# A change to a kernel

A Trainium2 kernel in raw Bass. Each change is traced through the code before it is run; then its result is given, and at the end why.

## The inputs

From the reference program:

~~~python
D_MODEL = 1024
BATCH = 1
SEQ = 256
DEPTH = 1
DEC_BATCH = 8
DEC_SEQ = 1
PAST_LEN = 2048
PAGE_SIZE = 128
N_META = 16
RET_HEADS = 4
RET_DK = 128
RET_DV = 256
RET_QK = RET_HEADS * RET_DK
RET_V = RET_HEADS * RET_DV
CHUNK = 128
LEAD_PAD = (-N_META) % CHUNK
ROPE_BASE = 10000.0
POOL_WINDOWS = (2, 4, 8, 16)
POOL_GROUPS = 4
POOL_GROUP_DIM = D_MODEL // 8
POOL_WIDTH = POOL_GROUPS * POOL_GROUP_DIM
POOL_BUF = max(POOL_WINDOWS) - 1
N_EXPERTS = 32
TOP_K = 4
D_FF = D_MODEL
SWIGLU_LIMIT = 7.0
SWIGLU_ALPHA = 1.702
MOE_BLOCK = 128
EPS = 1e-6
IN_WIDTHS = (RET_QK, RET_QK, RET_V, RET_V, POOL_WIDTH, D_MODEL, D_MODEL)
IN_TOTAL = sum(IN_WIDTHS)
IN_SPLITS = tuple(int(s) for s in np.cumsum(IN_WIDTHS)[:-1])
kernel_name = "gated_retention_pool_moe_step"
_drawn_inputs = setup_inputs
def setup_inputs(seed: int = 0) -> dict:
    key = jax.random.key(seed)
    ks = jax.random.split(key, 24)
    f32 = jnp.float32
    nrm = lambda k, shape, s: jax.random.normal(k, shape, f32) * s
    return {
        "x_prompt": nrm(ks[0], (BATCH, SEQ, D_MODEL), 1.0),
        "x_sample": nrm(ks[1], (DEC_BATCH, DEC_SEQ, D_MODEL), 1.0),
        "state_ret": nrm(ks[2], (DEPTH, DEC_BATCH, RET_HEADS, RET_DK, RET_DV), 0.5),
        "state_pool": nrm(ks[3], (DEPTH, DEC_BATCH, POOL_BUF, POOL_WIDTH), 1.0),
        "meta_tokens": nrm(ks[4], (N_META, D_MODEL), 1.0),
        "norm_mix": 1.0 + nrm(ks[5], (DEPTH, D_MODEL), 0.05),
        "w_in": nrm(ks[6], (DEPTH, D_MODEL, IN_TOTAL), D_MODEL ** -0.5),
        "ret_gn": 1.0 + nrm(ks[7], (DEPTH, RET_V), 0.05),
        "pool_w": nrm(ks[8], (DEPTH, POOL_GROUPS, POOL_GROUP_DIM, POOL_GROUP_DIM), POOL_GROUP_DIM ** -0.5),
        "pool_scale": 1.0 + nrm(ks[9], (DEPTH, POOL_WIDTH), 0.05),
        "w_ret_branch": nrm(ks[10], (DEPTH, RET_V, D_MODEL), RET_V ** -0.5),
        "w_pool_branch": nrm(ks[11], (DEPTH, POOL_WIDTH, D_MODEL), POOL_WIDTH ** -0.5),
        "w_out": nrm(ks[12], (DEPTH, D_MODEL, D_MODEL), D_MODEL ** -0.5),
        "norm_ffn": 1.0 + nrm(ks[13], (DEPTH, D_MODEL), 0.05),
        "w_router": nrm(ks[14], (DEPTH, D_MODEL, N_EXPERTS), D_MODEL ** -0.5),
        "b_router": nrm(ks[15], (DEPTH, N_EXPERTS), 0.01),
        "w_gate_up": nrm(ks[16], (DEPTH, N_EXPERTS, D_MODEL, 2 * D_FF), D_MODEL ** -0.5),
        "b_gate_up": nrm(ks[17], (DEPTH, N_EXPERTS, 2 * D_FF), 0.02),
        "w_down": nrm(ks[18], (DEPTH, N_EXPERTS, D_FF, D_MODEL), D_FF ** -0.5),
        "b_down": nrm(ks[19], (DEPTH, N_EXPERTS, D_MODEL), 0.02),
        "norm_final": 1.0 + nrm(ks[20], (D_MODEL,), 0.05),
    }
def setup_inputs(seed=0):
    import zlib
    import numpy as np
    out = dict(_drawn_inputs(seed))
    spreads = {}
    factors = {'b_gate_up': 5.648, 'b_down': 6.54}
    for name, (base, spread) in spreads.items():
        noise = np.random.default_rng([zlib.crc32(name.encode()), seed]).standard_normal(out[name].shape)
        drawn = base * np.exp(spread * noise) if base else spread * noise
        out[name] = __import__('jax').numpy.asarray(drawn.astype(out[name].dtype))
    for name, factor in factors.items():
        out[name] = (out[name] * factor).astype(out[name].dtype)
    return out
~~~

## The kernel

This version passes the check below. Parts that the changes do not touch are left out, as marked.

~~~python
from contextlib import ExitStack
import numpy as np
import concourse.bass as bass
from concourse import mybir
F32 = mybir.dt.float32
F32R = mybir.dt.float32r
I32 = mybir.dt.int32
U32 = mybir.dt.uint32
ALU = mybir.AluOpType
ACT = mybir.ActivationFunctionType
AX = mybir.AxisListType
P = 128
D = 1024
KD = D // P
NPR, NS, NM = 256, 8, 16
NT = NPR + NS
NA = NT + NM
H, DK, DV = 4, 128, 256
PG = 4
WINDOWS = (2, 4, 8, 16)
PBUF = 15
NE = 32
TOPK = 4
CAP = 64
NPASS = -(-NT // CAP)
NPAIR = NE // 2
ALPHA, LIMIT = 1.702, 7.0
EPS = 1e-6
PAST = 2048
FAR = 4096.0
SLOT = 2048
RING = 12
STAGE = 2
ORDER = ([(0, "gu", k) for k in range(8)] + [(1, "gu", k) for k in range(2)] + [(0, "dn", k) for k in range(4)]
         + [(1, "gu", k) for k in range(2, 8)] + [(1, "dn", k) for k in range(4)])
NCH = len(ORDER)
def ends_banks(i):
    return ORDER[i][1:] == ("gu", KD - 1)
COUNTED = [i for i in range(NCH) if not ends_banks(i)]
V0, K0, Q0, P0, G0, GA0, GB0 = 0, 8, 12, 16, 20, 28, 36
PROJ = [*range(8, 16), *range(4, 8), *range(0, 4), *range(24, 28), *range(16, 24), *range(28, 36), *range(36, 44)]
N_IN = len(PROJ)
T_POOL, T_YB, T_YA, T_OUT, T_END = 44, 48, 56, 64, 72
AUX_BANKS = {}
AUX_AFTER = {n: [] for n in range(-1, T_END)}
def _aux(after, name, banks):
    AUX_BANKS[name] = banks
    AUX_AFTER[after].append(name)
# ... lines 49 to 66 left out
AUX = [a for n in range(-1, T_END) for a in AUX_AFTER[n]]
AUX_AT = {a: i for i, a in enumerate(AUX)}
def bank_owner(i):
    last = 0
    for j in range(i):
        if set(AUX_BANKS[AUX[j]]) & set(AUX_BANKS[AUX[i]]):
            last = j + 1
    return last
CHUNKS = ([("in", n) for n in range(0, N_IN, 2)] + [("pb", c) for c in range(2)]
          + [("ret", c) for c in range(4)] + [("out", c) for c in range(4)])
MIX_SLOTS = 4
C_PB = N_IN // 2
C_RET, C_OUT = C_PB + 2, C_PB + 6
def last_tile(i):
    kind, c = CHUNKS[i]
    return {"in": c + 1, "pb": T_YB + 4 * c + 3, "ret": T_YA + 2 * c + 1, "out": T_OUT + 2 * c + 1}[kind]
ROOT_AFTER = {21: 0, 23: 1, 35: 2}
CONST = {}
# ... lines 85 to 90 left out
N_CONST = _o + (-_o) % 4
def constants():
    c = np.zeros((P, N_CONST), np.float32)
    def put(name, v):
        o, w = CONST[name]
        c[:, o:o + w] = v
# ... lines 97 to 120 left out
def log_decay():
    return np.log1p(-np.exp2(np.float32(-5.0) - np.arange(H, dtype=np.float32))).astype(np.float32)
CHUNK_DEC = [float(np.exp(np.float32(P) * g)) for g in log_decay()]
STEP_DEC = [float(np.exp(g)) for g in log_decay()]
def build(nc, ins, outs):
# ... lines 126 to 128 left out
    with ExitStack() as ctx:
        def sem(name):
            return ctx.enter_context(nc.semaphore(name))
        mixer_only = ExitStack()
        def sb(name, n, dt=F32, where=ctx):
            return where.enter_context(nc.sbuf_tensor(name, [P, n], dt))
        def msb(name, n):
            return sb(name, n, F32, mixer_only)
        ring = sb("ring", RING * SLOT)
        def slot(s):
            return ring[:, s * SLOT:(s + 1) * SLOT]
        early = [4 * SLOT]
        def in_ring(n):
            o = early[0]
            early[0] += n
            assert early[0] <= 8 * SLOT
            return ring[:, o:o + n]
# ... lines 146 to 157 left out
        def const(name):
            o, w = CONST[name]
            return consts[:, o:o + w]
# ... lines 161 to 166 left out
        norm_mix, gn_w, pool_scale, norm_ffn = (params[:, a:b] for a, b in ((0, 8), (8, 16), (16, 20), (20, 28)))
# ... lines 168 to 172 left out
        sumsq, rms, rstd = small[:, 40:43], small[:, 44:47], small[:, 48:51]
# ... lines 174 to 211 left out
        squares = qk[:, D:2 * D]
        z_sq = rs[:, 0:D]
        mixer_only.close()
        stage_hi = [sb(f"stage_hi{i}", SLOT, F32R) for i in range(STAGE)]
        stage_lo = [sb(f"stage_lo{i}", SLOT, F32R) for i in range(STAGE)]
        xe = sb("xe", KD * P).rearrange("p (k c) -> p k c", k=KD)
        x_parts = sb("x_parts", KD * 2 * P, F32R).rearrange("p (k j s c) -> p k j s c", k=KD, j=2, s=2)
        act_parts = sb("act_parts", KD * P, F32R).rearrange("p (k s c) -> p k s c", k=KD, s=2)
# ... lines 220 to 224 left out
        g_T = sb("g_T", 2 * NT).rearrange("p (j t) -> p j t", j=2)
        w_final = xe.rearrange("p k c -> p (k c)")
        out_sq = h_raw[:, 0:D]
        psum = ctx.enter_context(nc.psum_tensor("psum", [P, 8, 512], F32))
        def banks(a, n=1):
            return psum[:, a:a + n].rearrange("p b c -> p (b c)")
# ... lines 231 to 235 left out
        expert_in = [sem(f"expert_in{s}") for s in range(RING)]
# ... lines 237 to 252 left out
                             "place_ready"))
        dve_step, act_step, pool_step = sem("dve_step"), sem("act_step"), sem("pool_step")
        dve_loop = sem("dve_loop")
        chunk_used, split_hi, split_lo = sem("chunk_used"), sem("split_hi"), sem("split_lo")
        one_hot_ready, gated_ready, gathered, xe_dve, xe_act, x_hi, x_lo = (
            sem(n) for n in ("one_hot_ready", "gated_ready", "gathered", "xe_dve", "xe_act", "x_hi", "x_lo"))
        gu_done, raw_ready, hidden_turned, hidden_took, gate_clipped, silu_ready, act_ready = (
            sem(n) for n in ("gu_done", "raw_ready", "hidden_turned", "hidden_took", "gate_clipped", "silu_ready",
                             "act_ready"))
# ... lines 262 to 266 left out
        class Steps:
            def __init__(self, eng, s):
                self.eng, self.s, self.n, self.base = eng, s, 0, 0
            def __call__(self, ins):
                self.n += 1
                ins.then_inc(self.s, 1)
                return ins
            def wait(self):
                self.eng.wait_ge(self.s, self.n + self.base)
        def wait_taken(eng, n):
            if n < T_YB:
                eng.wait_ge(act_took, n + 1)
            elif n < T_OUT:
                eng.wait_ge(dve_took, n - T_YB + 1)
            else:
                eng.wait_ge(act_took, T_YB + n - T_OUT + 1)
        TILES = ((0, P), (P, P), (2 * P, NS))
        gu_w = ins["w_gate_up"].rearrange("l e (k p) f -> (l e) p k f", p=P)
        dn_w = ins["w_down"].rearrange("l e (k p) f -> (l e) p k f", p=P)
        def wait_used(eng, it, i):
            if i < 0:
                it, i = it - 1, i + NCH
            if ends_banks(i):
                eng.wait_ge(gu_done, 4 * (2 * it + ORDER[i][0]) + 4)
            else:
                eng.wait_ge(chunk_used, len(COUNTED) * it + COUNTED.index(i) + 1 + STAGE)
        def load_chunk(sp, p, i):
            j, part, k = ORDER[i]
            e, s = 2 * p + j, i % RING
            if part == "gu":
                src = gu_w[bass.ds(e, 1), :, k, :].rearrange("a p f -> p (a f)")
                sp.dma_start(slot(s), src).then_inc(expert_in[s], 16)
            else:
                src = dn_w[bass.ds(e, 1), :, 2 * k:2 * k + 2, :].rearrange("a p k f -> p (a k) f")
                sp.dma_start(slot(s).rearrange("p (k f) -> p k f", k=2), src).then_inc(expert_in[s], 16)
        block = ctx.enter_context(nc.Block())
        @block.sync
        def _(sp):
# ... lines 305 to 343 left out
            for s in range(MIX_SLOTS):
                sp.wait_ge(tile_done, last_tile(len(CHUNKS) - MIX_SLOTS + s) + 1)
                load_chunk(sp, 0, 8 + s)
            def pair(it, p, first=0):
                for i in range(first, NCH):
                    sp.wait_ge(split_lo, NCH * it + i + 1 - RING)
                    load_chunk(sp, p, i)
            pair(0, 0, RING)
            with sp.Fori(1, NPAIR) as p:
# ... lines 353 to 356 left out
                with sp.If(pairs > r * NPAIR):
                    with sp.Fori(0, NPAIR) as p:
                        pair(r * NPAIR + p, p)
            sp.wait_ge(split_lo, NCH * pairs)
            sp.dma_start(w_final, ins["norm_final"].rearrange("(a d) -> a d", a=1).broadcast_to([P, D])).then_inc(
                final_in, 16)
            for t, (c0, n) in enumerate(TILES):
# ... lines 364 to 372 left out
        def _(pool):
            step = Steps(pool, pool_step)
            nc.gpsimd.memset(tok[0:64, 2, :], 0.0).then_inc(cleared, 1)
            nc.gpsimd.dma_start(consts[:, :], ins["consts"]).then_inc(consts_in, 16)
            for o, name, n in ((0, "norm_mix", 8), (8, "ret_gn", 8), (16, "pool_scale", 4), (20, "norm_ffn", 8)):
                pool.dma_start(rows[o:o + n, 0:P], ins[name].rearrange("l (a p) -> (l a) p", p=P)).then_inc(rows_in, 16)
# ... lines 379 to 385 left out
            pool.dma_start(w_router, ins["w_router"].rearrange("l (k p) e -> p (l k) e", p=P)).then_inc(misc_in, 16)
            pool.dma_start(b_router[:, :], ins["b_router"].broadcast_to([P, NE])).then_inc(misc_in, 16)
            pool.dma_start(pool_sample[0, :, 0:PBUF - 1, :], state_pool[0, :, 1:PBUF, :]).then_inc(stored, 16)
            def only_k(b):
                if b >= 2:
                    pool.wait_ge(aux_done, AUX_AT[("outer", b - 2)] + 1)
                nc.gpsimd.tensor_scalar(k_only[0:NS, b % 2].rearrange("p h d -> p (h d)"), k_sm[0:NS, :],
                                        ident[0:NS, b:b + 1], None, ALU.mult).then_inc(k_only_ready, 1)
            def decay_state(b):
                pool.wait_ge(state_in[b % 4], 16 * (b // 4 + 1))
                for h in range(H):
                    last = nc.gpsimd.tensor_scalar(state_s[:, b % 4, h], state_s[:, b % 4, h], STEP_DEC[h], None,
                                                   ALU.mult)
                last.then_inc(state_decayed, 1)
# ... lines 400 to 402 left out
            for g, w in enumerate(WINDOWS):
# ... lines 404 to 418 left out
                nc.gpsimd.tensor_tensor(pooled[:, g, NPR:NT], hist_sum[:, g], p_s[:, g],
                                        ALU.subtract).then_inc(pooled_ready, 1)
            pool.wait_ge(aux_took, AUX_AT[("k", 3)] + 1)
            only_k(0)
# ... lines 423 to 439 left out
            pool.dma_start(pool_sample[0, :, PBUF - 1, :], p_rows[32:32 + NS, :]).then_inc(stored, 16)
            nc.gpsimd.memset(route[:, :, :, :], 0.0).then_inc(zeroed, 1)
            nc.gpsimd.memset(top_f[:, :, :], float(NE)).then_inc(zeroed, 1)
            pool.wait_ge(h_T_ready, KD)
            pool.wait_ge(chosen_ready, 1)
            nc.gpsimd.memset(g_T[:, :, :], 0.0).then_inc(chunk_used, STAGE)
            nc.gpsimd.memset(out_sb[:, :, :], 0.0).then_inc(out_ready, 4)
            pool.wait_ge(out_ready, 4)
            pool.dma_start(out_sb[0:NE, 0, :], ins["b_down"].rearrange("l e d -> (l e) d")).then_inc(bias_in, 16)
        @block.tensor
        def _(pe):
# ... lines 451 to 525 left out
            def read_state(b):
                pe.wait_ge(aux_took, AUX_AT[("outer", b)] + 1)
                for h in range(H):
                    for v in range(2):
                        m = 2 * h + v
                        last = mm(psum[:, 3, m * NS + b:m * NS + b + 1], state_s[:, b % 4, h, v * P:(v + 1) * P],
                                  q_s[:, h, b:b + 1], start=True, stop=True)
                last.then_inc(outer_read, 1)
# ... lines 534 to 550 left out
            for n in range(T_END):
# ... lines 552 to 559 left out
                elif n < T_YB:
# ... lines 561 to 564 left out
                    pe.wait_ge(pooled_ready, g + 1)
                    mm(o[:, 0:NT], pool_w[:, g], pooled[:, g], start=True, stop=True).then_inc(tile_done, 1)
                    continue
                elif n < T_YA:
# ... lines 569 to 630 left out
            last.then_inc(placed, 1)
            pe.wait_ge(gated_ready, 1)
            for t, (c0, n) in enumerate(TILES):
                last = pe.transpose(psum[0:NE, 3, c0:c0 + n], gates[0:n, t], ident[0:n, 0:n])
            last.then_inc(gates_turned, 1)
            def scatter(it):
                pe.wait_ge(out_ready, 4 * it + 4)
                pe.wait_ge(g_T_ready, 2 * it + 2)
                for d in range(KD):
                    if d >= 2:
                        pe.wait_ge(y_added, KD * it + d - 1)
                    for j in range(2):
                        last = mm(psum[:, 6 + d % 2, 0:NT], out_sb[:, j, d * P:(d + 1) * P], g_T[:, j], start=j == 0,
                                  stop=j == 1)
                    last.then_inc(scattered, 1)
            def chunk(it, i):
                j, part, k = ORDER[i]
                hi, lo = stage_hi[i % STAGE], stage_lo[i % STAGE]
                pe.wait_ge(split_lo, NCH * it + i + 1)
                if part == "gu":
                    x = x_parts[:, k, j].rearrange("p s c -> p (s c)")
                    if k == 0 and j == 0:
                        pe.wait_ge(x_lo, it + 1)
                    for n in range(4):
                        mm(psum[:, n], x, hi[:, n * 512:(n + 1) * 512], start=k == 0, stop=False)
                        last = mm(psum[:, n], x, lo[:, n * 512:(n + 1) * 512], start=False, stop=k == KD - 1)
                        if ends_banks(i):
                            last.then_inc(gu_done, 1)
                    if not ends_banks(i):
                        last.then_inc(chunk_used, 1)
                else:
                    if k == 0:
                        pe.wait_ge(act_ready, 2 * it + j + 1)
                        if j == 1:
                            pe.wait_ge(g_T_ready, 2 * it + 4)
                    for f in (2 * k, 2 * k + 1):
                        x = act_parts[:, f].rearrange("p s c -> p (s c)")
                        for n in range(2):
                            c = (f % 2) * D + n * 512
                            mm(psum[:, 4 + n], x, hi[:, c:c + 512], start=f == 0, stop=False)
                            last = mm(psum[:, 4 + n], x, lo[:, c:c + 512], start=False, stop=f == KD - 1)
                    last.then_inc(chunk_used, 1)
            def turn_hidden(it, j):
                e = 2 * it + j
                if j == 0:
                    pe.wait_ge(y_added, KD * it + KD)
                for m in range(16):
                    if m % 4 == 0:
                        pe.wait_ge(raw_ready, 4 * e + 1 + m // 4)
                    last = mm(psum[:, 6 + m // 8, (m % 8) * CAP:(m % 8 + 1) * CAP], h_raw[:, m * P:(m + 1) * P],
                              const("twin"), start=True, stop=True)
                    if m % 8 == 7:
                        last.then_inc(hidden_turned, 1)
            def pair(it):
                pe.wait_ge(one_hot_ready, it + 1)
                pe.wait_ge(out_ready, 4 * it + 4)
                for k in range(KD):
                    for t, (_, n) in enumerate(TILES):
                        last = mm(psum[:, 4 + k // 4, (k % 4) * P:(k % 4 + 1) * P], normed[0:n, t, k * P:(k + 1) * P],
                                  one_hot[0:n, t].rearrange("p j c -> p (j c)"), start=t == 0, stop=t == 2)
                last.then_inc(gathered, 1)
                scatter(it)
                for i in range(NCH):
                    if ORDER[i] == (1, "gu", 0):
                        turn_hidden(it, 0)
                    if ORDER[i] == (1, "dn", 0):
                        turn_hidden(it, 1)
                        pe.wait_ge(gated_ready, it + 2)
                        pe.wait_ge(out_ready, 4 * it + 6)
                        for j in range(2):
                            for t, (c0, n) in enumerate(TILES):
                                last = pe.transpose(psum[:, 4 + j, c0:c0 + n],
                                                    gated[0:n, t, j].rearrange("p s c -> p (s c)"), ident[0:n, 0:n])
                        last.then_inc(gates_turned, 1)
                    chunk(it, i)
            pe.wait_ge(pairs_ready, 1)
            pe.wait_ge(bias_in, 16)
            pe.wait_ge(h_T_ready, KD)
# ... lines 709 to 713 left out
            scatter(pairs)
            pe.wait_ge(y_added, KD * pairs + KD)
            for t, (c0, n) in enumerate(TILES):
                for d in range(KD):
# ... lines 718 to 720 left out
        def _(act_e):
            step = Steps(act_e, act_step)
            A = nc.scalar.activation
# ... lines 724 to 728 left out
            for t, n in enumerate((P, P, 48)):
                A(rms[0:n, t:t + 1], sumsq[0:n, t:t + 1], ACT.Sqrt, bias=const("eps")[0:n], scale=1.0 / D).then_inc(
                    rms_done, 1)
            act_e.wait_ge(params_ready, 2)
            for k in range(KD):
                act_e.wait_ge(x_turned, k + 1)
                A(u_T[:, k, 0:NT], psum[:, 4 + k % 4, 0:NT], ACT.Copy, scale=norm_mix[:, k:k + 1]).then_inc(u_ready, 1)
                A(u_T[:, k, NT:NA], psum[:, 4 + k % 4, 288:304], ACT.Copy, scale=norm_mix[:, k:k + 1]).then_inc(
                    u_ready, 1)
            for n in range(T_YB):
# ... lines 739 to 776 left out
            for n in range(T_OUT, T_END):
                act_e.wait_ge(tile_done, n + 1)
                nc.scalar.copy(u_T[:, n - T_OUT, 0:NT], psum[:, n % 3, 0:NT]).then_inc(act_took, 1)
            act_e.wait_ge(ret_out, 16)
            for t, (_, n) in enumerate(TILES):
                act_e.wait_ge(h_ready, t + 1)
                A(z_sq[0:n], tok[0:n, t], ACT.Square, accum_out=sumsq[0:n, t:t + 1]).then_inc(sq_done, 1)
                act_e.wait_ge(sq_done, t + 1)
            for t, (_, n) in enumerate(TILES):
                A(rms[0:n, t:t + 1], sumsq[0:n, t:t + 1], ACT.Sqrt, bias=const("eps")[0:n], scale=1.0 / D).then_inc(
                    rms_done, 1)
            for k in range(KD):
                act_e.wait_ge(xn_turned, k + 1)
                A(xn_T[:, k], psum[:, 1 + k % 2, 0:NT], ACT.Copy, scale=norm_ffn[:, k:k + 1]).then_inc(xn_T_ready, 1)
            act_e.wait_ge(neg_ready, 1)
            act_e.wait_ge(zeroed, 2)
            for t, (_, n) in enumerate(TILES):
                A(expd[0:n, t], logits[0:n, t], ACT.Exp, bias=neg_top[0:n, t:t + 1]).then_inc(exp_ready, 1)
            for k in range(KD):
                act_e.wait_ge(h_turned, k + 1)
                nc.scalar.copy(y_T[:, k], psum[:, 6 + k % 2, 0:NT]).then_inc(h_T_ready, 1)
            act_e.wait_ge(gates_turned, 1)
            act_e.wait_ge(chunk_used, STAGE)
            nc.scalar.copy(g_T[0:NE, 0], psum[0:NE, 3, 0:NT]).then_inc(g_T_ready, 2)
            def split(it, i):
                act_e.wait_ge(expert_in[i % RING], 16 * (2 * it + i // RING + 1))
                wait_used(act_e, it, i - STAGE)
                nc.scalar.copy(stage_hi[i % STAGE][:, :], slot(i % RING)).then_inc(split_hi, 1)
            def take_hidden(it, j):
                e = 2 * it + j
                for n in range(4):
                    act_e.wait_ge(gu_done, 4 * e + n + 1)
                    nc.scalar.copy(h_raw[:, n * 512:(n + 1) * 512], psum[:, n]).then_inc(raw_ready, 1)
            def take_down(it, j):
                wait_used(act_e, it, ORDER.index((j, "dn", 3)))
                for n in range(2):
                    nc.scalar.copy(out_sb[:, j, n * 512:(n + 1) * 512], psum[:, 4 + n]).then_inc(out_ready, 1)
            def silu(it, j):
                act_e.wait_ge(gate_clipped, 2 * it + j + 1)
                A(hs[:, :, :], hg[:, :, :], ACT.Silu, scale=ALPHA).then_inc(silu_ready, 1)
            def pair(it):
                split(it, 0)
                split(it, 1)
                act_e.wait_ge(gathered, it + 1)
                for k in range(4, KD):
                    last = A(xe[:, k], psum[:, 5, (k - 4) * P:(k - 3) * P], ACT.Copy, scale=norm_ffn[:, k:k + 1])
                last.then_inc(xe_act, 1)
                act_e.wait_ge(xe_act, it + 1)
                act_e.wait_ge(xe_dve, it + 1)
                nc.scalar.copy(x_parts[:, :, :, 0].rearrange("p k j c -> p (k j) c"),
                               xe.rearrange("p k (j c) -> p (k j) c", j=2)).then_inc(x_hi, 1)
                for i in range(2, 9):
                    split(it, i)
                take_hidden(it, 0)
                split(it, 9)
                split(it, 10)
                silu(it, 0)
                for i in range(11, 16):
                    split(it, i)
                take_down(it, 0)
                for i in range(16, 21):
                    split(it, i)
                take_hidden(it, 1)
                split(it, 21)
                act_e.wait_ge(gates_turned, it + 2)
                for j in range(2):
                    nc.scalar.copy(g_T[:, j], psum[:, 4 + j, 0:NT]).then_inc(g_T_ready, 1)
                silu(it, 1)
                split(it, 22)
                split(it, 23)
                take_down(it, 1)
            act_e.wait_ge(pairs_ready, 1)
            pairs = act_e.value_load(pairs_i[0:1, 0:1], min_val=NPAIR, max_val=NPAIR * NPASS)
# ... lines 850 to 853 left out
            for t, (_, n) in enumerate(TILES):
                act_e.wait_ge(y_taken, t + 1)
                A(out_sq[0:n], normed[0:n, t], ACT.Square, accum_out=sumsq[0:n, t:t + 1]).then_inc(y_sq, 1)
                act_e.wait_ge(y_sq, t + 1)
            for t, (_, n) in enumerate(TILES):
                A(rms[0:n, t:t + 1], sumsq[0:n, t:t + 1], ACT.Sqrt, bias=const("eps")[0:n], scale=1.0 / D).then_inc(
                    y_rms, 1)
        @block.vector
        def _(dve):
            V = nc.vector
# ... lines 864 to 942 left out
            for t, n in enumerate((P, P, 48)):
                V.tensor_scalar(normed[0:n, t], tok[0:n, t], rstd[0:n, t:t + 1], None, ALU.mult).then_inc(x_scaled, 1)
            for n in range(T_OUT):
                if K0 <= n < P0:
# ... lines 947 to 961 left out
                elif T_YB <= n < T_YA:
                    d = n - T_YB
                    dve.wait_ge(tile_done, n + 1)
                    dve.wait_ge(act_took, N_IN)
                    V.tensor_tensor(gate_b[:, d], psum[:, n % 3, 0:NT], gate_b[:, d], ALU.mult).then_inc(dve_took, 1)
                elif T_YA <= n:
                    d = n - T_YA
# ... lines 969 to 991 left out
            for t, (_, n) in enumerate(TILES):
                V.tensor_scalar(normed[0:n, t], tok[0:n, t], rstd[0:n, t:t + 1], None, ALU.mult).then_inc(xn_ready, 1)
            dve.wait_ge(logits_done, 1)
            dve.wait_ge(zeroed, 2)
# ... lines 996 to 1031 left out
            V.tensor_tensor(gates[:, :, :], gates[:, :, :],
                            gate_rec.rearrange("p (t a) -> p t a", a=1).broadcast_to([P, 3, NE]),
                            ALU.mult).then_inc(gated_ready, 1)
            dve.wait_ge(gated_ready, 1)
            step(V.tensor_scalar(gates_s[:, :, :], gates[:, :, :], 1.0 / ALPHA, None, ALU.mult))
            step(V.tensor_scalar(place[:, :, :], chosen[:, :, :], -FAR, FAR, ALU.mult, ALU.add))
# ... lines 1038 to 1049 left out
            V.tensor_copy(pairs_i[0:1, 0:1], pairs_f).then_inc(pairs_ready, 1)
            loop = Steps(dve, dve_loop)
            iota = const("iota").rearrange("p (t j c) -> p t j c", t=1, j=1).broadcast_to([P, 3, 2, CAP])
            nf = norm_ffn[:, 0:4].rearrange("p (k c) -> p k c", c=1).broadcast_to([P, 4, P])
            def bias(e, m0):
                return b_gu[:, bass.ds(e, 1), m0:m0 + KD].rearrange("p a (m c) -> p (a m) c", c=1).broadcast_to(
                    [P, KD, CAP])
            def split(it, i):
                dve.wait_ge(split_hi, NCH * it + i + 1)
                V.tensor_tensor(stage_lo[i % STAGE][:, :], slot(i % RING), stage_hi[i % STAGE][:, :].bitcast(F32),
                                ALU.subtract).then_inc(split_lo, 1)
            def add_scattered(it, tiles):
                for d in tiles:
                    dve.wait_ge(scattered, KD * it + d + 1)
                    V.tensor_tensor(y_T[:, d], y_T[:, d], psum[:, 6 + d % 2, 0:NT], ALU.add).then_inc(y_added, 1)
            def swiglu(it, j, p):
                e, n = 2 * p + j, 2 * it + j
                dve.wait_ge(hidden_turned, 2 * n + 1)
                V.tensor_tensor(hg, psum[:, 6].rearrange("p (m c) -> p m c", m=KD), bias(e, 0),
                                ALU.add).then_inc(hidden_took, 1)
                dve.wait_ge(hidden_took, 2 * n + 1)
                V.tensor_scalar(hg, hg, LIMIT, None, ALU.min).then_inc(gate_clipped, 1)
                dve.wait_ge(hidden_turned, 2 * n + 2)
                V.tensor_tensor(hu, psum[:, 7].rearrange("p (m c) -> p m c", m=KD), bias(e, KD),
                                ALU.add).then_inc(hidden_took, 1)
                dve.wait_ge(hidden_took, 2 * n + 2)
                loop(V.tensor_scalar(hu, hu, LIMIT, -LIMIT, ALU.min, ALU.max))
                loop.wait()
                dve.wait_ge(silu_ready, n + 1)
                loop(V.scalar_tensor_tensor(hg, hu, 1.0, hs, ALU.add, ALU.mult))
                loop.wait()
                loop(V.tensor_copy(act_parts[:, :, 0], hg))
                loop.wait()
                V.tensor_tensor(act_parts[:, :, 1], hg, act_parts[:, :, 0].bitcast(F32), ALU.subtract).then_inc(
                    act_ready, 1)
            LOOP_STEPS = 6
            def pair(r, p):
                it = r * NPAIR + p
                loop.base, loop.n = it * LOOP_STEPS, 0
                dve.wait_ge(place_ready, r + 1)
                V.tensor_tensor(one_hot, iota, place[:, :, bass.ds(2 * p, 2)].rearrange(
                    "p t (j c) -> p t j c", c=1).broadcast_to([P, 3, 2, CAP]), ALU.is_equal).then_inc(one_hot_ready, 1)
                split(it, 0)
                split(it, 1)
                dve.wait_ge(one_hot_ready, it + 1)
                for j in range(2):
                    last = V.tensor_tensor(
                        gated[:, :, j], one_hot[:, :, j].rearrange("p t (s c) -> p t s c", s=1).broadcast_to(
                            [P, 3, 2, CAP]),
                        gates_s[:, :, bass.ds(2 * p + j, 1)].rearrange("p t (s c) -> p t s c", s=1).broadcast_to(
                            [P, 3, 2, CAP]), ALU.mult)
                last.then_inc(gated_ready, 1)
                dve.wait_ge(gathered, it + 1)
                V.tensor_tensor(xe[:, 0:4], psum[:, 4].rearrange("p (k c) -> p k c", k=4), nf, ALU.mult).then_inc(
                    xe_dve, 1)
                dve.wait_ge(x_hi, it + 1)
                V.tensor_tensor(x_parts[:, :, :, 1].rearrange("p k j c -> p (k j) c"),
                                xe.rearrange("p k (j c) -> p (k j) c", j=2),
                                x_parts[:, :, :, 0].bitcast(F32).rearrange("p k j c -> p (k j) c"),
                                ALU.subtract).then_inc(x_lo, 1)
                add_scattered(it, range(KD))
                for i in range(2, 10):
                    split(it, i)
                swiglu(it, 0, p)
                for i in range(10, 22):
                    split(it, i)
                swiglu(it, 1, p)
                split(it, 22)
                split(it, 23)
                assert loop.n == LOOP_STEPS
            dve.wait_ge(pairs_ready, 1)
            pairs = dve.value_load(pairs_i[0:1, 0:1], min_val=NPAIR, max_val=NPAIR * NPASS)
            with dve.Fori(0, NPASS) as r:
                with dve.If(pairs > r * NPAIR):
                    with dve.Fori(0, NPAIR) as p:
                        pair(r, p)
                    V.tensor_scalar(place[:, :, :], place[:, :, :], float(CAP), None, ALU.subtract).then_inc(
                        place_ready, 1)
            add_scattered(pairs, range(KD))
# ... lines 1129 to 1136 left out
            for t, (_, n) in enumerate(TILES):
                V.scalar_tensor_tensor(normed[0:n, t], normed[0:n, t], rstd[0:n, t:t + 1], w_final[0:n], ALU.mult,
                                       ALU.mult).then_inc(y_ready, 1)
_INS = ["x_prompt", "x_sample", "state_ret", "state_pool", "meta_tokens", "norm_mix", "w_in", "ret_gn", "pool_w",
        "pool_scale", "w_ret_branch", "w_pool_branch", "w_out", "norm_ffn", "w_router", "b_router", "w_gate_up",
        "b_gate_up", "w_down", "b_down", "norm_final"]
_OUTS = [(1, NPR, D), (NS, 1, D), (1, 1, H, DK, DV), (1, 1, PBUF, PG * P), (1, NS, H, DK, DV), (1, NS, PBUF, PG * P)]
def kernel(**inputs):
    import numpy as _np
    import concourse.bacc as _bacc
    from concourse.bass_utils import run_bass_kernel_spmd as _run
    nc = _bacc.Bacc("TRN2", target_bir_lowering=False, num_devices=1)
    arrays = {f"in_{n}": _np.ascontiguousarray(inputs[n]) for n in _INS}
    arrays["in_consts"] = constants()
    ins = {n[3:]: nc.dram_tensor(n, a.shape, F32, kind="ExternalInput").ap() for n, a in arrays.items()}
    outs = [nc.dram_tensor(f"out_{i}", s, F32, kind="ExternalOutput").ap() for i, s in enumerate(_OUTS)]
    build(nc, ins, outs)
    r = _run(nc, [arrays], core_ids=[0])
    return tuple(r.results[0][f"out_{i}"] for i in range(len(_OUTS)))
~~~

## The check

Each version is built for the chip and then run in the instruction-level simulator with its race detector on. The run must end, and the outputs must be finite and agree with the reference within bounds. A version can fail by a data race, a semaphore race, a deadlock, NaN or inf, wrong values, a read of memory that it has not written, or a refusal by the build. The simulator fills memory that was never written with NaN and refuses most reads of bytes that still belong to an earlier tile.

## Change 1, to the kernel above

~~~diff
--- before.py
+++ after.py
@@ -30,13 +30,16 @@
 FAR = 4096.0
 SLOT = 2048
 RING = 12
-STAGE = 2
+STAGE = 4
+HALF = SLOT // 2
 ORDER = ([(0, "gu", k) for k in range(8)] + [(1, "gu", k) for k in range(2)] + [(0, "dn", k) for k in range(4)]
          + [(1, "gu", k) for k in range(2, 8)] + [(1, "dn", k) for k in range(4)])
 NCH = len(ORDER)
-def ends_banks(i):
-    return ORDER[i][1:] == ("gu", KD - 1)
-COUNTED = [i for i in range(NCH) if not ends_banks(i)]
+UNITS = [(*c, h) for c in ORDER for h in range(2)]
+NU = len(UNITS)
+def ends_banks(u):
+    return UNITS[u][1:3] == ("gu", KD - 1)
+COUNTED = [u for u in range(NU) if not ends_banks(u)]
 V0, K0, Q0, P0, G0, GA0, GB0 = 0, 8, 12, 16, 20, 28, 36
 PROJ = [*range(8, 16), *range(4, 8), *range(0, 4), *range(24, 28), *range(16, 24), *range(28, 36), *range(36, 44)]
 N_IN = len(PROJ)
@@ -212,8 +215,8 @@
         squares = qk[:, D:2 * D]
         z_sq = rs[:, 0:D]
         mixer_only.close()
-        stage_hi = [sb(f"stage_hi{i}", SLOT, F32R) for i in range(STAGE)]
-        stage_lo = [sb(f"stage_lo{i}", SLOT, F32R) for i in range(STAGE)]
+        stage_hi = [sb(f"stage_hi{i}", HALF, F32R) for i in range(STAGE)]
+        stage_lo = [sb(f"stage_lo{i}", HALF, F32R) for i in range(STAGE)]
         xe = sb("xe", KD * P).rearrange("p (k c) -> p k c", k=KD)
         x_parts = sb("x_parts", KD * 2 * P, F32R).rearrange("p (k j s c) -> p k j s c", k=KD, j=2, s=2)
         act_parts = sb("act_parts", KD * P, F32R).rearrange("p (k s c) -> p k s c", k=KD, s=2)
@@ -253,9 +256,9 @@
                              "place_ready"))
         dve_step, act_step, pool_step = sem("dve_step"), sem("act_step"), sem("pool_step")
         dve_loop = sem("dve_loop")
-        chunk_used, split_hi, split_lo = sem("chunk_used"), sem("split_hi"), sem("split_lo")
-        one_hot_ready, gated_ready, gathered, xe_dve, xe_act, x_hi, x_lo = (
-            sem(n) for n in ("one_hot_ready", "gated_ready", "gathered", "xe_dve", "xe_act", "x_hi", "x_lo"))
+        half_used, split_hi, split_lo = sem("half_used"), sem("split_hi"), sem("split_lo")
+        one_hot_ready, gated_ready, gathered, xe_ready, x_hi, x_lo = (
+            sem(n) for n in ("one_hot_ready", "gated_ready", "gathered", "xe_ready", "x_hi", "x_lo"))
         gu_done, raw_ready, hidden_turned, hidden_took, gate_clipped, silu_ready, act_ready = (
             sem(n) for n in ("gu_done", "raw_ready", "hidden_turned", "hidden_took", "gate_clipped", "silu_ready",
                              "act_ready"))
@@ -283,13 +286,14 @@
         TILES = ((0, P), (P, P), (2 * P, NS))
         gu_w = ins["w_gate_up"].rearrange("l e (k p) f -> (l e) p k f", p=P)
         dn_w = ins["w_down"].rearrange("l e (k p) f -> (l e) p k f", p=P)
-        def wait_used(eng, it, i):
-            if i < 0:
-                it, i = it - 1, i + NCH
-            if ends_banks(i):
-                eng.wait_ge(gu_done, 4 * (2 * it + ORDER[i][0]) + 4)
+        def wait_used(eng, it, u):
+            if u < 0:
+                it, u = it - 1, u + NU
+            if ends_banks(u):
+                j, _, _, h = UNITS[u]
+                eng.wait_ge(gu_done, 4 * (2 * it + j) + 2 * h + 2)
             else:
-                eng.wait_ge(chunk_used, len(COUNTED) * it + COUNTED.index(i) + 1 + STAGE)
+                eng.wait_ge(half_used, len(COUNTED) * it + COUNTED.index(u) + 1 + STAGE)
         def load_chunk(sp, p, i):
             j, part, k = ORDER[i]
             e, s = 2 * p + j, i % RING
@@ -346,7 +350,7 @@
                 load_chunk(sp, 0, 8 + s)
             def pair(it, p, first=0):
                 for i in range(first, NCH):
-                    sp.wait_ge(split_lo, NCH * it + i + 1 - RING)
+                    sp.wait_ge(split_lo, NU * it + 2 * (i + 1 - RING))
                     load_chunk(sp, p, i)
             pair(0, 0, RING)
             with sp.Fori(1, NPAIR) as p:
@@ -357,7 +361,7 @@
                 with sp.If(pairs > r * NPAIR):
                     with sp.Fori(0, NPAIR) as p:
                         pair(r * NPAIR + p, p)
-            sp.wait_ge(split_lo, NCH * pairs)
+            sp.wait_ge(split_lo, NU * pairs)
             sp.dma_start(w_final, ins["norm_final"].rearrange("(a d) -> a d", a=1).broadcast_to([P, D])).then_inc(
                 final_in, 16)
             for t, (c0, n) in enumerate(TILES):
@@ -442,7 +446,7 @@
             nc.gpsimd.memset(top_f[:, :, :], float(NE)).then_inc(zeroed, 1)
             pool.wait_ge(h_T_ready, KD)
             pool.wait_ge(chosen_ready, 1)
-            nc.gpsimd.memset(g_T[:, :, :], 0.0).then_inc(chunk_used, STAGE)
+            nc.gpsimd.memset(g_T[:, :, :], 0.0).then_inc(half_used, STAGE)
             nc.gpsimd.memset(out_sb[:, :, :], 0.0).then_inc(out_ready, 4)
             pool.wait_ge(out_ready, 4)
             pool.dma_start(out_sb[0:NE, 0, :], ins["b_down"].rearrange("l e d -> (l e) d")).then_inc(bias_in, 16)
@@ -643,33 +647,32 @@
                         last = mm(psum[:, 6 + d % 2, 0:NT], out_sb[:, j, d * P:(d + 1) * P], g_T[:, j], start=j == 0,
                                   stop=j == 1)
                     last.then_inc(scattered, 1)
-            def chunk(it, i):
-                j, part, k = ORDER[i]
-                hi, lo = stage_hi[i % STAGE], stage_lo[i % STAGE]
-                pe.wait_ge(split_lo, NCH * it + i + 1)
+            def use(it, u):
+                j, part, k, h = UNITS[u]
+                hi, lo = stage_hi[u % STAGE], stage_lo[u % STAGE]
+                pe.wait_ge(split_lo, NU * it + u + 1)
                 if part == "gu":
                     x = x_parts[:, k, j].rearrange("p s c -> p (s c)")
-                    if k == 0 and j == 0:
+                    if u == 0:
                         pe.wait_ge(x_lo, it + 1)
-                    for n in range(4):
-                        mm(psum[:, n], x, hi[:, n * 512:(n + 1) * 512], start=k == 0, stop=False)
-                        last = mm(psum[:, n], x, lo[:, n * 512:(n + 1) * 512], start=False, stop=k == KD - 1)
-                        if ends_banks(i):
+                    for n in range(2):
+                        mm(psum[:, 2 * h + n], x, hi[:, n * 512:(n + 1) * 512], start=k == 0, stop=False)
+                        last = mm(psum[:, 2 * h + n], x, lo[:, n * 512:(n + 1) * 512], start=False, stop=k == KD - 1)
+                        if ends_banks(u):
                             last.then_inc(gu_done, 1)
-                    if not ends_banks(i):
-                        last.then_inc(chunk_used, 1)
+                    if not ends_banks(u):
+                        last.then_inc(half_used, 1)
                 else:
-                    if k == 0:
+                    f = 2 * k + h
+                    if f == 0:
                         pe.wait_ge(act_ready, 2 * it + j + 1)
                         if j == 1:
                             pe.wait_ge(g_T_ready, 2 * it + 4)
-                    for f in (2 * k, 2 * k + 1):
-                        x = act_parts[:, f].rearrange("p s c -> p (s c)")
-                        for n in range(2):
-                            c = (f % 2) * D + n * 512
-                            mm(psum[:, 4 + n], x, hi[:, c:c + 512], start=f == 0, stop=False)
-                            last = mm(psum[:, 4 + n], x, lo[:, c:c + 512], start=False, stop=f == KD - 1)
-                    last.then_inc(chunk_used, 1)
+                    x = act_parts[:, f].rearrange("p s c -> p (s c)")
+                    for n in range(2):
+                        mm(psum[:, 4 + n], x, hi[:, n * 512:(n + 1) * 512], start=f == 0, stop=False)
+                        last = mm(psum[:, 4 + n], x, lo[:, n * 512:(n + 1) * 512], start=False, stop=f == KD - 1)
+                    last.then_inc(half_used, 1)
             def turn_hidden(it, j):
                 e = 2 * it + j
                 if j == 0:
@@ -690,10 +693,10 @@
                                   one_hot[0:n, t].rearrange("p j c -> p (j c)"), start=t == 0, stop=t == 2)
                 last.then_inc(gathered, 1)
                 scatter(it)
-                for i in range(NCH):
-                    if ORDER[i] == (1, "gu", 0):
+                for u in range(NU):
+                    if UNITS[u] == (1, "gu", 0, 0):
                         turn_hidden(it, 0)
-                    if ORDER[i] == (1, "dn", 0):
+                    if UNITS[u] == (1, "dn", 0, 0):
                         turn_hidden(it, 1)
                         pe.wait_ge(gated_ready, it + 2)
                         pe.wait_ge(out_ready, 4 * it + 6)
@@ -702,7 +705,7 @@
                                 last = pe.transpose(psum[:, 4 + j, c0:c0 + n],
                                                     gated[0:n, t, j].rearrange("p s c -> p (s c)"), ident[0:n, 0:n])
                         last.then_inc(gates_turned, 1)
-                    chunk(it, i)
+                    use(it, u)
             pe.wait_ge(pairs_ready, 1)
             pe.wait_ge(bias_in, 16)
             pe.wait_ge(h_T_ready, KD)
@@ -796,54 +799,48 @@
                 act_e.wait_ge(h_turned, k + 1)
                 nc.scalar.copy(y_T[:, k], psum[:, 6 + k % 2, 0:NT]).then_inc(h_T_ready, 1)
             act_e.wait_ge(gates_turned, 1)
-            act_e.wait_ge(chunk_used, STAGE)
+            act_e.wait_ge(half_used, STAGE)
+            A(sumsq[0:1, 0:1], sumsq[0:1, 0:1], ACT.Silu)
             nc.scalar.copy(g_T[0:NE, 0], psum[0:NE, 3, 0:NT]).then_inc(g_T_ready, 2)
-            def split(it, i):
-                act_e.wait_ge(expert_in[i % RING], 16 * (2 * it + i // RING + 1))
-                wait_used(act_e, it, i - STAGE)
-                nc.scalar.copy(stage_hi[i % STAGE][:, :], slot(i % RING)).then_inc(split_hi, 1)
+            def split(it, *units):
+                for u in units:
+                    i, h = u // 2, u % 2
+                    if h == 0:
+                        act_e.wait_ge(expert_in[i % RING], 16 * (2 * it + i // RING + 1))
+                    wait_used(act_e, it, u - STAGE)
+                    nc.scalar.copy(stage_hi[u % STAGE][:, :], slot(i % RING)[:, h * HALF:(h + 1) * HALF]).then_inc(
+                        split_hi, 1)
             def take_hidden(it, j):
                 e = 2 * it + j
                 for n in range(4):
                     act_e.wait_ge(gu_done, 4 * e + n + 1)
                     nc.scalar.copy(h_raw[:, n * 512:(n + 1) * 512], psum[:, n]).then_inc(raw_ready, 1)
             def take_down(it, j):
-                wait_used(act_e, it, ORDER.index((j, "dn", 3)))
+                wait_used(act_e, it, UNITS.index((j, "dn", 3, 1)))
                 for n in range(2):
                     nc.scalar.copy(out_sb[:, j, n * 512:(n + 1) * 512], psum[:, 4 + n]).then_inc(out_ready, 1)
             def silu(it, j):
                 act_e.wait_ge(gate_clipped, 2 * it + j + 1)
                 A(hs[:, :, :], hg[:, :, :], ACT.Silu, scale=ALPHA).then_inc(silu_ready, 1)
             def pair(it):
-                split(it, 0)
-                split(it, 1)
-                act_e.wait_ge(gathered, it + 1)
-                for k in range(4, KD):
-                    last = A(xe[:, k], psum[:, 5, (k - 4) * P:(k - 3) * P], ACT.Copy, scale=norm_ffn[:, k:k + 1])
-                last.then_inc(xe_act, 1)
-                act_e.wait_ge(xe_act, it + 1)
-                act_e.wait_ge(xe_dve, it + 1)
+                split(it, 0, 1, 2, 3)
+                act_e.wait_ge(xe_ready, 2 * it + 2)
                 nc.scalar.copy(x_parts[:, :, :, 0].rearrange("p k j c -> p (k j) c"),
                                xe.rearrange("p k (j c) -> p (k j) c", j=2)).then_inc(x_hi, 1)
-                for i in range(2, 9):
-                    split(it, i)
+                split(it, *range(4, 18))
                 take_hidden(it, 0)
-                split(it, 9)
-                split(it, 10)
+                split(it, 18, 19)
                 silu(it, 0)
-                for i in range(11, 16):
-                    split(it, i)
+                split(it, *range(20, 32))
                 take_down(it, 0)
-                for i in range(16, 21):
-                    split(it, i)
+                split(it, *range(32, 42))
                 take_hidden(it, 1)
-                split(it, 21)
+                split(it, 42, 43)
+                silu(it, 1)
                 act_e.wait_ge(gates_turned, it + 2)
                 for j in range(2):
                     nc.scalar.copy(g_T[:, j], psum[:, 4 + j, 0:NT]).then_inc(g_T_ready, 1)
-                silu(it, 1)
-                split(it, 22)
-                split(it, 23)
+                split(it, *range(44, 48))
                 take_down(it, 1)
             act_e.wait_ge(pairs_ready, 1)
             pairs = act_e.value_load(pairs_i[0:1, 0:1], min_val=NPAIR, max_val=NPAIR * NPASS)
@@ -1050,19 +1047,22 @@
             V.tensor_copy(pairs_i[0:1, 0:1], pairs_f).then_inc(pairs_ready, 1)
             loop = Steps(dve, dve_loop)
             iota = const("iota").rearrange("p (t j c) -> p t j c", t=1, j=1).broadcast_to([P, 3, 2, CAP])
-            nf = norm_ffn[:, 0:4].rearrange("p (k c) -> p k c", c=1).broadcast_to([P, 4, P])
+            def nf(q):
+                return norm_ffn[:, 4 * q:4 * q + 4].rearrange("p (k c) -> p k c", c=1).broadcast_to([P, 4, P])
             def bias(e, m0):
                 return b_gu[:, bass.ds(e, 1), m0:m0 + KD].rearrange("p a (m c) -> p (a m) c", c=1).broadcast_to(
                     [P, KD, CAP])
-            def split(it, i):
-                dve.wait_ge(split_hi, NCH * it + i + 1)
-                V.tensor_tensor(stage_lo[i % STAGE][:, :], slot(i % RING), stage_hi[i % STAGE][:, :].bitcast(F32),
-                                ALU.subtract).then_inc(split_lo, 1)
+            def split(it, *units):
+                for u in units:
+                    i, h = u // 2, u % 2
+                    dve.wait_ge(split_hi, NU * it + u + 1)
+                    V.tensor_tensor(stage_lo[u % STAGE][:, :], slot(i % RING)[:, h * HALF:(h + 1) * HALF],
+                                    stage_hi[u % STAGE][:, :].bitcast(F32), ALU.subtract).then_inc(split_lo, 1)
             def add_scattered(it, tiles):
                 for d in tiles:
                     dve.wait_ge(scattered, KD * it + d + 1)
                     V.tensor_tensor(y_T[:, d], y_T[:, d], psum[:, 6 + d % 2, 0:NT], ALU.add).then_inc(y_added, 1)
-            def swiglu(it, j, p):
+            def swiglu(it, j, p, *meanwhile):
                 e, n = 2 * p + j, 2 * it + j
                 dve.wait_ge(hidden_turned, 2 * n + 1)
                 V.tensor_tensor(hg, psum[:, 6].rearrange("p (m c) -> p m c", m=KD), bias(e, 0),
@@ -1074,6 +1074,7 @@
                                 ALU.add).then_inc(hidden_took, 1)
                 dve.wait_ge(hidden_took, 2 * n + 2)
                 loop(V.tensor_scalar(hu, hu, LIMIT, -LIMIT, ALU.min, ALU.max))
+                split(it, *meanwhile)
                 loop.wait()
                 dve.wait_ge(silu_ready, n + 1)
                 loop(V.scalar_tensor_tensor(hg, hu, 1.0, hs, ALU.add, ALU.mult))
@@ -1089,8 +1090,7 @@
                 dve.wait_ge(place_ready, r + 1)
                 V.tensor_tensor(one_hot, iota, place[:, :, bass.ds(2 * p, 2)].rearrange(
                     "p t (j c) -> p t j c", c=1).broadcast_to([P, 3, 2, CAP]), ALU.is_equal).then_inc(one_hot_ready, 1)
-                split(it, 0)
-                split(it, 1)
+                split(it, 0, 1)
                 dve.wait_ge(one_hot_ready, it + 1)
                 for j in range(2):
                     last = V.tensor_tensor(
@@ -1100,22 +1100,25 @@
                             [P, 3, 2, CAP]), ALU.mult)
                 last.then_inc(gated_ready, 1)
                 dve.wait_ge(gathered, it + 1)
-                V.tensor_tensor(xe[:, 0:4], psum[:, 4].rearrange("p (k c) -> p k c", k=4), nf, ALU.mult).then_inc(
-                    xe_dve, 1)
+                for q in range(2):
+                    V.tensor_tensor(xe[:, 4 * q:4 * q + 4], psum[:, 4 + q].rearrange("p (k c) -> p k c", k=4),
+                                    nf(q), ALU.mult).then_inc(xe_ready, 1)
+                add_scattered(it, (0, 1))
+                split(it, 2)
+                add_scattered(it, (2,))
                 dve.wait_ge(x_hi, it + 1)
                 V.tensor_tensor(x_parts[:, :, :, 1].rearrange("p k j c -> p (k j) c"),
                                 xe.rearrange("p k (j c) -> p (k j) c", j=2),
                                 x_parts[:, :, :, 0].bitcast(F32).rearrange("p k j c -> p (k j) c"),
                                 ALU.subtract).then_inc(x_lo, 1)
-                add_scattered(it, range(KD))
-                for i in range(2, 10):
-                    split(it, i)
-                swiglu(it, 0, p)
-                for i in range(10, 22):
-                    split(it, i)
+                add_scattered(it, (3,))
+                split(it, 3)
+                add_scattered(it, (4, 5, 6, 7))
+                split(it, *range(4, 20))
+                swiglu(it, 0, p, 20)
+                split(it, *range(21, 44))
                 swiglu(it, 1, p)
-                split(it, 22)
-                split(it, 23)
+                split(it, *range(44, 48))
                 assert loop.n == LOOP_STEPS
             dve.wait_ge(pairs_ready, 1)
             pairs = dve.value_load(pairs_i[0:1, 0:1], min_val=NPAIR, max_val=NPAIR * NPASS)
~~~

### Trace

1. Hunks in order.
 - Constants: `STAGE` 2→4, `HALF` = 1024, `UNITS` (48), `ends_banks` and `COUNTED` by unit.
 - SBUF: `stage_hi`/`stage_lo` become four tiles of 1024 each.
 - Semaphores: `half_used` replaces `chunk_used`; `xe_ready` replaces `xe_dve` and `xe_act`.
 - `wait_used`: unit index, with `gu_done` by half.
 - SP: `split_lo` thresholds. Pool: memset increments `half_used` by 4.
 - PE: `chunk` becomes `use`, on banks 0-3 and 4-5; the pair loop runs over units.
 - ACT: a `Silu` on `sumsq[0:1, 0:1]`, split by unit, the xe part removed, `silu(it, 1)` moved before the g_T copies.
 - DVE: `nf(q)`, split by unit, `meanwhile`, both halves of xe, interleaved adds.

2. Space and numbering. Old staging: 2 tiles × 2048 × 4 B, twice, 32768 B per partition. New: 4 × 1024 × 4 B, twice, also 32768 B. `UNITS[2i+h]` is chunk i, half h. Bank-ending chunks are i=7 and i=19, so units 14, 15, 38 and 39; `COUNTED` has 44 entries. No growth.

3. Is `half_used` consistent? The memset gives 4. At it=0, u=0, `wait_used(-4)` becomes it=-1, unit 44, index 40: 44·(-1)+40+1+4 = 1. Units -3, -2, -1 give 2, 3, 4. All are met by the memset, which ACT already waits out with `half_used, STAGE`. Unit 4 waits for unit 0: 0+0+1+4 = 5, the first PE increment. Unit 20 waits for 16, index 14: 19; PE has then added units 0-13 and 16, that is 15, plus 4 = 19. Next pair, u=0: 44·0+40+5 = 45, and unit 44 is PE's 41st increment, 45. PE's first increment follows `bias_in`, which follows the memset on Pool through `out_ready`. The counts agree.

4. Are `gu_done` thresholds right? Unit 14 increments twice (banks 0, 1), unit 15 twice (banks 2, 3). Staging unit 18 waits 4·2it+2, unit 19 waits +4, units 42 and 43 wait 4(2it+1)+2 and +4. `take_hidden` waits 4e+n+1 and reads bank n; bank `2h+n` is written in that order. The Trainium skill states that matmuls complete in program order, so each threshold names its own matmul.

5. Matmul data. A gate/up half h holds columns 1024h onward: slices 0:512 and 512:1024 go to banks 2h and 2h+1. A down chunk is stored as two rows of 1024, so half h is f=2k+h, `start=f==0` at unit 20 or 40. `stop` is at f=7. Each bank sees hi then lo with the correct start; shapes remain 128×512, one bank.

6. Can a stage buffer be overwritten too soon? ACT writes `stage_hi[u%4]` after use of u-4. DVE writes `stage_lo[u%4]` after `split_hi` NU·it+u+1, which follows that same ACT wait. DVE's read of `stage_hi` for u-4 precedes `split_lo`, which `use` waited for. DVE order is 0, 1, 2, 3, 4-19, 20, 21-43, 44-47, so counts name units. Closed by `pe.wait_ge(split_lo, NU * it + u + 1)`.

7. Ring slots. Load i=12 waits 2·1 = 2: chunk 0, both halves. Middle i=18: 14, through chunk 6. Last i=23: 24, chunk 11. Next pair i=0: 48-22 = 26, units 24 and 25, chunk 12 in slot 0. ACT waits `expert_in` only at h=0, and h=1 follows in ACT's own stream; DVE reaches the slot only after `split_hi`. Each reload is covered for both readers.

8. xe. The removed ACT part took waits on `gathered`, `xe_act` and `xe_dve`. DVE now waits `gathered`, reads banks 4 and 5, writes both halves, incrementing `xe_ready` twice. ACT waits 2it+2 before x_hi; DVE waits x_hi before x_lo, so its own writes are awaited as well. May ACT overwrite x_parts while PE reads the former pair? `xe_ready` follows `gathered`, which follows unit 47 on PE. Banks 4 and 5 are rewritten first at unit 20, after `act_ready`, which DVE issues later. The former pair's ACT read of xe was awaited by x_hi. `nf(1)` covers norm_ffn columns 4-7, matching the old per-k scales.

9. Deadlock at the start of a pair? DVE splits 0 and 1, then adds 0 and 1, then split 2. ACT does splits 0-3 with no need of this pair's xe; they need units 44-47 of the last pair. PE `scatter` at d=2 needs y_added 8it+1, at d=7 8it+6. DVE's stop at x_hi needs only `xe_ready`, already raised. PE reaches unit 0 after the scatter, needs x_lo, and ACT split 4 needs unit 0 used. Nothing points backwards.

10. Middle of a pair. ACT finishes split 17 (needs use 13), then `take_hidden(0)` needs units 14 and 15, whose splits exist. DVE splits 18 and 19 need ACT's, issued after `take_hidden`. PE turns hidden, then uses 16-19. In `swiglu(0, …, 20)`, DVE's split 20 waits for ACT split 20, behind `silu(it, 0)`. That silu needs `gate_clipped`, already raised before; split 20 needs use 16, reachable after `turn_hidden`. Then `silu_ready` is available, `act_ready` follows, and PE can run unit 20. ACT split 24 needs unit 20. No cycle, even with the inserted split. `loop.n` still adds 3 per swiglu, 6 in all, and `loop.wait()` after the split still awaits the hu clamp.

11. End of a pair. ACT: splits through 41 (use 37), `take_hidden(1)` (units 38, 39), splits 42 and 43, `silu(1)`. DVE reaches split 43, then swiglu(1) needs `hidden_turned`, raised by PE before its gated transposes. Those need `out_ready` 4it+6, from `take_down(0)`, earlier on ACT. Then gates_turned, g_T copies, unit 40. Moving silu ahead closes no loop. `take_down(0)` waits unit 27, index 25, before reading banks 4-5; the transposes into them wait for its increments.

12. gated reuse: the next pair's DVE write comes after its split 44, whose `split_hi` ACT raised after `gates_turned`. hs reuse: the next silu follows a later `gate_clipped`, after DVE's read. Both are ordered.

13. The new `A(sumsq[0:1, 0:1], …, ACT.Silu)`. Is the byte written? The FFN norm's Square wrote it and ACT waited `sq_done`. Its reader, the Sqrt, is on ACT, a strict FIFO by the Trainium skill, and `gates_turned` lies downstream of that norm. It does not increment anything. No later printed line reads the value: the final Square rewrites it through `accum_out` before Sqrt, after waits on the loop's results. The cell is finite, input and output start alike, and Silu with default bias is already used. The value is a harmless discard.

14. Tail: SP waits NU·pairs, after the last x_lo, before `w_final` overwrites xe. The largest value is 48·80 = 3840 for `split_lo`. Some tail lines are left out; the printed ones hold together.

15. Weighing: no fault found. The riskiest new access is DVE's split 20 inside swiglu, closed because `gate_clipped` is raised before it and `silu(it, 0)` precedes ACT's split 20. Second is the in-place Silu with no increment, closed by ACT's wait for `gates_turned`, downstream of that norm, and, against the later overwrite, by the waits on the loop's results. The forecast is that it passes.

Verdict before the run: it passes the check (chance of passing: 88 in 100).

### Result

The version passed the check.

## Why change 1 passed

A near version deadlocked:

~~~text
DeadlockException: Deadlock detected!
simulate(): machine quiescent with 7 timeline(s) still parked — deadlock:
  Core 0: ACT waits for PE, PE waits for DVE, DVE waits for ACT.
  The program has branches, so an instruction said to be still to come may never run.
  Core 0: ACT is stuck at I-3043 (TensorCopy, kernel.py:811): half_used (Sem173) is 40 and must be >= 41. PE I-2018 (Matmult, kernel.py:660) adds 1 on each pass of its loop, and PE is stuck in that loop at I-2375; 43 more instructions would add to it.
[cut]
~~~

From that version to this one:

~~~diff
--- before.py
+++ after.py
@@ -1063,5 +1063,5 @@
                     dve.wait_ge(scattered, KD * it + d + 1)
                     V.tensor_tensor(y_T[:, d], y_T[:, d], psum[:, 6 + d % 2, 0:NT], ALU.add).then_inc(y_added, 1)
-            def swiglu(it, j, p, meanwhile):
+            def swiglu(it, j, p, *meanwhile):
                 e, n = 2 * p + j, 2 * it + j
                 dve.wait_ge(hidden_turned, 2 * n + 1)
@@ -1075,5 +1075,5 @@
                 dve.wait_ge(hidden_took, 2 * n + 2)
                 loop(V.tensor_scalar(hu, hu, LIMIT, -LIMIT, ALU.min, ALU.max))
-                split(it, meanwhile)
+                split(it, *meanwhile)
                 loop.wait()
                 dve.wait_ge(silu_ready, n + 1)
@@ -1118,6 +1118,6 @@
                 swiglu(it, 0, p, 20)
                 split(it, *range(21, 44))
-                swiglu(it, 1, p, 44)
-                split(it, *range(45, 48))
+                swiglu(it, 1, p)
+                split(it, *range(44, 48))
                 assert loop.n == LOOP_STEPS
             dve.wait_ge(pairs_ready, 1)
~~~

The place that could most easily break is a DVE `split` inside `swiglu`, before `act_ready`. ACT's split of unit u first waits for PE's use of unit u-4.

For `swiglu(it, 0, p, 20)` that is unit 16, a gate/up unit, which needs no `act_ready` from this swiglu. In the second call, `swiglu(it, 1, p)` leaves `meanwhile` empty, and `split(it, *range(44, 48))` follows `act_ready`.

The near version passed 44 there. ACT's split 44 waits for unit 40, which is `(1, "dn", 0, 0)`. PE holds unit 40 behind `pe.wait_ge(act_ready, 2 * it + j + 1)`, and DVE raises that only after its own split 44.

The message fits: `half_used` is 40 and must be >= 41. At it=0, `COUNTED.index(40)` is 36, and 36+1+4 = 41. It names the cycle ACT, PE, DVE; it does not print the waits of PE (I-2375) and DVE, which are likely `act_ready` and `split_hi`.

The rule comes from the code: work placed before an `act_ready` increment must not need a unit that waits for that same increment. The near version's cycle of semaphore waits would likely hang a chip too (not run).

The trace in hindsight. The forecast was right. Step 10 decided it: "split 20 needs use 16", and unit 16 lies ahead of the down units on PE. Step 15 named this same access as the riskiest, though its summary repeats only the silu order and not unit 16. Step 6 lists DVE's splits 44-47 after 21-43, but step 11 does not say that they come after the second swiglu, the order that the near version broke. The recounts agree: index 14 and 19 for unit 16, index 25 for unit 27, index 40 and 45 for unit 44, 26 for the next pair's first load, 3840 at most for `split_lo`. The pass settles, for the simulator, the added Silu of step 13 and the tail of step 14, part of which rested on left-out lines.

To carry over. When a staging split is moved ahead of the signal that frees a consumer, compute which earlier unit its buffer reuse waits for (here u-4), and check that this unit does not itself wait for that signal.
